# Order of the HGRN state updates and the last value turn in the mixer step schedule

A Trainium2 kernel in raw Bass, reviewed for correctness before it was run.

## The reference

~~~python
import jax, jax.numpy as jnp
from jax import lax
import numpy as np
D_MODEL = 1024
BATCH = 1
SEQ = 512
DEPTH = 2
HGRN_HEADS = 4
HGRN_DIM = 128
HGRN_WIDTH = HGRN_HEADS * HGRN_DIM
CHUNK = 64
ATTN_HEADS = 8
KV_HEADS = 2
HEAD_DIM = 64
ATTN_WIDTH = ATTN_HEADS * HEAD_DIM
KV_WIDTH = KV_HEADS * HEAD_DIM
GROUP = ATTN_HEADS // KV_HEADS
WINDOW = 128
BLOCK = 128
ROPE_THETA = 500000.0
ROPE_DIM = HEAD_DIM // 4
MIX_WIDTH = HGRN_WIDTH + ATTN_WIDTH
IN_SIZES = (HGRN_WIDTH, HGRN_WIDTH, HGRN_WIDTH, HGRN_WIDTH,
            ATTN_WIDTH, KV_WIDTH, KV_WIDTH)
IN_WIDTH = sum(IN_SIZES)
IN_SPLITS = tuple(int(s) for s in np.cumsum(IN_SIZES)[:-1])
D_FF = 2816
N_MOD = 9
EPS = 1e-6
kernel_name = "hymba_hgrn2_swa_sink_macaron_adaln"
def rmsnorm(x, w):
    xf = x.astype(jnp.float32)
    y = xf * lax.rsqrt(jnp.mean(xf * xf, axis=-1, keepdims=True) + EPS)
    return (y * w.astype(jnp.float32)).astype(x.dtype)
def swiglu(h, w_gate, w_up, w_down):
    return (jax.nn.silu(h @ w_gate) * (h @ w_up)) @ w_down
def partial_rope(t, pos):
    inv_freq = ROPE_THETA ** (-jnp.arange(0, ROPE_DIM, 2, dtype=jnp.float32) / ROPE_DIM)
    ang = pos.astype(jnp.float32)[..., None] * inv_freq
    cos = jnp.cos(ang)[:, :, None, :].astype(t.dtype)
    sin = jnp.sin(ang)[:, :, None, :].astype(t.dtype)
    t1 = t[..., : ROPE_DIM // 2]
    t2 = t[..., ROPE_DIM // 2: ROPE_DIM]
    return jnp.concatenate([t1 * cos - t2 * sin, t2 * cos + t1 * sin, t[..., ROPE_DIM:]], axis=-1)
def hgrn2_mixer(q, f_logit, i, g, lb, norm_w):
    B, T, _ = q.shape
    n = T // CHUNK
    dt = q.dtype
    lb = lb.astype(jnp.float32)
    fl = f_logit.astype(jnp.float32)
    log_f = jnp.logaddexp(jnp.log(lb), jnp.log1p(-lb) + jax.nn.log_sigmoid(fl))
    k = (1.0 - lb) * jax.nn.sigmoid(-fl)
    def to_chunks(t):
        return t.astype(jnp.float32).reshape(B, n, CHUNK, HGRN_HEADS, HGRN_DIM).transpose(1, 0, 3, 2, 4)
    qc = to_chunks(q) * (HGRN_DIM ** -0.5)
    kc, vc, gc = to_chunks(k), to_chunks(i), to_chunks(log_f)
    tril = jnp.tril(jnp.ones((CHUNK, CHUNK), dtype=bool))[:, :, None]
    def step(S, inp):
        qx, kx, vx, gx = inp
        b = jnp.cumsum(gx, axis=-2)
        o_inter = jnp.einsum('bhtd,bhde->bhte', qx * jnp.exp(b), S)
        diff = b[:, :, :, None, :] - b[:, :, None, :, :]
        decay = jnp.exp(jnp.where(tril, diff, -jnp.inf))
        att = jnp.einsum('bhtd,bhtsd,bhsd->bhts', qx, decay, kx)
        o_intra = jnp.einsum('bhts,bhse->bhte', att, vx)
        b_last = b[:, :, -1:, :]
        S_new = jnp.exp(b_last[:, :, 0, :])[..., None] * S + jnp.einsum(
            'bhsd,bhse->bhde', kx * jnp.exp(b_last - b), vx)
        return S_new, o_inter + o_intra
    S0 = jnp.zeros((B, HGRN_HEADS, HGRN_DIM, HGRN_DIM), jnp.float32)
    _, o = lax.scan(step, S0, (qc, kc, vc, gc))
    o = o.transpose(1, 0, 3, 2, 4).reshape(B, T, HGRN_HEADS, HGRN_DIM)
    o = rmsnorm(o, norm_w) * jax.nn.silu(g.astype(jnp.float32).reshape(B, T, HGRN_HEADS, HGRN_DIM))
    return o.reshape(B, T, HGRN_WIDTH).astype(dt)
def swa_sink_mixer(q, k, v, pos, q_norm_w, k_norm_w, sinks):
    B, T, _ = q.shape
    nb = T // BLOCK
    dt = q.dtype
    q = partial_rope(rmsnorm(q.reshape(B, T, ATTN_HEADS, HEAD_DIM), q_norm_w), pos)
    k = partial_rope(rmsnorm(k.reshape(B, T, KV_HEADS, HEAD_DIM), k_norm_w), pos)
    v = v.reshape(B, T, KV_HEADS, HEAD_DIM)
    qb = q.reshape(B, nb, BLOCK, KV_HEADS, GROUP, HEAD_DIM)
    def band(t):
        tb = t.reshape(B, nb, BLOCK, KV_HEADS, HEAD_DIM)
        prev = jnp.concatenate([jnp.zeros_like(tb[:, :1]), tb[:, :-1]], axis=1)
        return jnp.concatenate([prev, tb], axis=2)
    kb, vb = band(k), band(v)
    s = jnp.einsum('bnqkgd,bnskd->bkgnqs', qb, kb).astype(jnp.float32) * (HEAD_DIM ** -0.5)
    qi = jnp.arange(BLOCK)[:, None]
    kj = jnp.arange(2 * BLOCK)[None, :] - BLOCK
    delta = qi - kj
    blk = jnp.arange(nb)[:, None, None]
    valid = ((delta >= 0) & (delta < WINDOW))[None] & (blk * BLOCK + kj[None] >= 0)
    s = jnp.where(valid, s, -jnp.inf)
    sink = sinks.astype(jnp.float32).reshape(KV_HEADS, GROUP)[None, :, :, None, None, None]
    m = jnp.maximum(jnp.max(s, axis=-1, keepdims=True), sink)
    p = jnp.exp(s - m)
    p = p / (jnp.sum(p, axis=-1, keepdims=True) + jnp.exp(sink - m))
    o = jnp.einsum('bkgnqs,bnskd->bnqkgd', p, vb.astype(jnp.float32))
    return o.reshape(B, T, ATTN_WIDTH).astype(dt)
def setup_inputs(seed: int = 0) -> dict:
    key = jax.random.key(seed)
    ks = jax.random.split(key, 24)
    nrm = lambda k, shape, s: jax.random.normal(k, shape, jnp.float32) * s
    gain = lambda k, shape: 1.0 + nrm(k, shape, 0.05)
    x = nrm(ks[0], (BATCH, SEQ, D_MODEL), 1.0)
    c = nrm(ks[1], (BATCH, D_MODEL), 1.0)
    positions = (jnp.arange(SEQ, dtype=jnp.int32)[None, :]
                 + jax.random.randint(ks[2], (BATCH, 1), 0, 1024, dtype=jnp.int32))
    return {
        "x": x,
        "c": c,
        "positions": positions,
        "ada_w": nrm(ks[3], (DEPTH, D_MODEL, N_MOD * D_MODEL), 0.5 * D_MODEL ** -0.5),
        "ada_b": nrm(ks[4], (DEPTH, N_MOD * D_MODEL), 0.02),
        "norm_ffn1": gain(ks[5], (DEPTH, D_MODEL)),
        "ffn1_w_gate": nrm(ks[6], (DEPTH, D_MODEL, D_FF), D_MODEL ** -0.5),
        "ffn1_w_up": nrm(ks[7], (DEPTH, D_MODEL, D_FF), D_MODEL ** -0.5),
        "ffn1_w_down": nrm(ks[8], (DEPTH, D_FF, D_MODEL), D_FF ** -0.5),
        "norm_mix": gain(ks[9], (DEPTH, D_MODEL)),
        "w_in": nrm(ks[10], (DEPTH, D_MODEL, IN_WIDTH), D_MODEL ** -0.5),
        "lb_logits": nrm(ks[11], (DEPTH, HGRN_WIDTH), 1.0),
        "hgrn_norm": gain(ks[12], (DEPTH, HGRN_DIM)),
        "q_norm": gain(ks[13], (DEPTH, HEAD_DIM)),
        "k_norm": gain(ks[14], (DEPTH, HEAD_DIM)),
        "sinks": nrm(ks[15], (DEPTH, ATTN_HEADS), 1.0),
        "w_out": nrm(ks[16], (DEPTH, MIX_WIDTH, D_MODEL), MIX_WIDTH ** -0.5),
        "norm_ffn2": gain(ks[17], (DEPTH, D_MODEL)),
        "ffn2_w_gate": nrm(ks[18], (DEPTH, D_MODEL, D_FF), D_MODEL ** -0.5),
        "ffn2_w_up": nrm(ks[19], (DEPTH, D_MODEL, D_FF), D_MODEL ** -0.5),
        "ffn2_w_down": nrm(ks[20], (DEPTH, D_FF, D_MODEL), D_FF ** -0.5),
    }
def reference(x, c, positions, ada_w, ada_b, norm_ffn1, ffn1_w_gate, ffn1_w_up, ffn1_w_down,
              norm_mix, w_in, lb_logits, hgrn_norm, q_norm, k_norm, sinks, w_out,
              norm_ffn2, ffn2_w_gate, ffn2_w_up, ffn2_w_down):
    B = x.shape[0]
    lb_cum = jnp.cumsum(jax.nn.softmax(lb_logits.astype(jnp.float32), axis=0), axis=0)
    lower_bounds = lb_cum - lb_cum[0:1]
    c_act = jax.nn.silu(c)
    for l in range(DEPTH):
        mod = (c_act @ ada_w[l] + ada_b[l]).reshape(B, N_MOD, 1, D_MODEL)
        sh1, sc1, g1, shm, scm, gm, sh2, sc2, g2 = [mod[:, j] for j in range(N_MOD)]
        h = rmsnorm(x, norm_ffn1[l]) * (1.0 + sc1) + sh1
        x = x + 0.5 * g1 * swiglu(h, ffn1_w_gate[l], ffn1_w_up[l], ffn1_w_down[l])
        h = rmsnorm(x, norm_mix[l]) * (1.0 + scm) + shm
        proj = h @ w_in[l]
        hq, hf, hi, hg, aq, ak, av = jnp.split(proj, IN_SPLITS, axis=-1)
        o_hgrn = hgrn2_mixer(hq, hf, hi, hg, lower_bounds[l], hgrn_norm[l])
        o_attn = swa_sink_mixer(aq, ak, av, positions, q_norm[l], k_norm[l], sinks[l])
        x = x + gm * (jnp.concatenate([o_hgrn, o_attn], axis=-1) @ w_out[l])
        h = rmsnorm(x, norm_ffn2[l]) * (1.0 + sc2) + sh2
        x = x + 0.5 * g2 * swiglu(h, ffn2_w_gate[l], ffn2_w_up[l], ffn2_w_down[l])
    return x
_drawn_inputs = setup_inputs
def setup_inputs(seed=0):
    import zlib
    import numpy as np
    out = dict(_drawn_inputs(seed))
    spreads = {}
    factors = {'norm_ffn1': 4.685,
     'hgrn_norm': 5.781,
     'q_norm': 8.0,
     'k_norm': 8.0,
     'sinks': 200.0,
     'norm_ffn2': 5.28}
    for name, (base, spread) in spreads.items():
        noise = np.random.default_rng([zlib.crc32(name.encode()), seed]).standard_normal(out[name].shape)
        drawn = base * np.exp(spread * noise) if base else spread * noise
        out[name] = __import__('jax').numpy.asarray(drawn.astype(out[name].dtype))
    for name, factor in factors.items():
        out[name] = (out[name] * factor).astype(out[name].dtype)
    return out
~~~

## The kernel before

This version deadlocked:

~~~text
DeadlockException: Deadlock detected!
simulate(): machine quiescent with 8 timeline(s) still parked — deadlock:
  core 0 I-1770: parked on SemWait { wait: SyncWait { sync_type: semaphore, id: 159, ant_name: Some("o_done"), wait_mode: sem_ge_reg, wait_value: None, wait_reg: Some("Activation_tmp_1660") }, receive_overhead_ns: 8 }
  core 0 I-1771: parked on DeviceAcquire { device: Engine { engine: Activation, component: WAIT_STAGE }, role: OTHER, parts: DeviceParts { mask: 65535, mode: 0 } }
  core 0 I-1773: parked on DeviceAcquire { device: Engine { engine: Activation, component: WAIT_STAGE }, role: OTHER, parts: DeviceParts { mask: 65535, mode: 0 } }
  core 0 I-4274: parked on SemWait { wait: SyncWait { sync_type: semaphore, id: 150, ant_name: Some("turn_read"), wait_mode: sem_ge_reg, wait_value: None, wait_reg: Some("PE_tmp_4270") }, receive_overhead_ns: 12 }
  core 0 I-7021: parked on SemWait { wait: SyncWait { sync_type: semaphore, id: 157, ant_name: Some("upd_done"), wait_mode: sem_ge_reg, wait_value: None, wait_reg: Some("DVE_tmp_6889") }, receive_overhead_ns: 7 }
  core 0 I-7023: parked on DeviceAcquire { device: Engine { engine: DVE, component: WAIT_STAGE }, role: OTHER, parts: DeviceParts { mask: 65535, mode: 0 } }
  core 0 I-7918: parked on SemWait { wait: SyncWait { sync_type: semaphore, id: 96, ant_name: Some("barrier_Pool_Activation_PE_DVE_SP_gather"), wait_mode: sem_ge_imm, wait_value: Some(4), wait_reg: None }, receive_overhead_ns: 8 }
[cut]
~~~

Parts that the change does not touch are left out, as marked.

~~~python
from contextlib import ExitStack
import numpy as np
import concourse.bass as bass
from concourse import mybir
ALU = mybir.AluOpType
ACT = mybir.ActivationFunctionType
F32 = mybir.dt.float32
F32R = mybir.dt.float32r
I32 = mybir.dt.int32
AX_X = mybir.AxisListType.X
P = 128
DEPTH = 2
D = 1024
T = 512
KD = D // P
NT = T // P
F = 2816
FT = F // P
HH, HD = 4, 128
AH, KVH, AD = 8, 2, 64
QK = AH + KVH
ROPE_HALF = AD // 8
ROPE_THETA = 500000.0
N_MOD = 9
EPS = 1e-6
IN_TILES = 22
LEVELS = 7
NEG = -1e30
TWO_PI = float(2 * np.pi)
TWO_PI_PARTS = (6.28125, 4058 / 2.0 ** 21, 3.0199159795074593e-07)
PI_BELOW = 3.1415925
MAGIC = 1.5 * 2.0 ** 23
GU = 2 * FT
DN = 2 * KD
HALF = FT // 2
P_GU1, P_DN1 = 0, GU
P_IN = P_DN1 + DN
P_OUT = P_IN + IN_TILES
P_GU2 = P_OUT + KD
P_DN2 = P_GU2 + GU
PANELS = P_DN2 + DN
WIDE = HALF * P
C_ADAB, C_NORM = 0, N_MOD * KD
C_LB = C_NORM + 3 * KD
C_HNORM = C_LB + HH
C_C = C_HNORM + 1
N_COLS = C_C + KD
ADA_RING = 4
ADA_EARLY = 2
ADA_ITERATIONS = (10, 4, 4)
ADA_FIRST = (0, 10, 14)
ADA_UNITS = 18
assert ADA_UNITS == 2 * N_MOD and ADA_UNITS - ADA_FIRST[2] == 2 * ADA_EARLY
ADA_SHARE = ((0, 3), (3, 6), (6, 8), (8, 8))
IN_ORDER = [4, 5, 6, 7, 0, 1, 2, 3, 16, 17, 18, 19, 20, 21, 8, 9, 10, 11, 12, 13, 14, 15]
K_F, K_Q, K_V, K_G, K_AQ, K_AK, K_AV = "f", "q", "v", "g", "aq", "ak", "av"
KINDS = [K_Q] * 4 + [K_F] * 4 + [K_V] * 4 + [K_G] * 4 + [K_AQ] * 4 + [K_AK, K_AV]
TURNED = (K_V, K_AQ, K_AK, K_AV)
TURN_OF = {}
for _i, _c in enumerate(IN_ORDER):
    if KINDS[_c] in TURNED:
        TURN_OF[_i] = len(TURN_OF)
TURNS = len(TURN_OF)
A_UNITS = 4 * NT
def attention_at(u):
    steps = []
    if 0 <= u - 1 < A_UNITS:
        steps += [("prob", u - 1)]
    if 0 <= u - 2 < A_UNITS:
        steps += [("weigh", u - 2)]
    if u < A_UNITS:
        steps += [("score", u)]
        if u % 4 == 3:
            steps += [("sink", u // 4)]
    if u >= 2 and (u - 2) % 4 == 3:
        steps += [("anorm", (u - 2) // 4)]
    return steps
MIX_STEPS = []
for _i in range(8):
    MIX_STEPS += [("prod", (_i, 0)), ("prod", (_i, 1)), ("split", _i), ("read", _i)]
    if _i == 4:
        MIX_STEPS += [("ones", 0)]
MIX_STEPS += [("prod", (8, 0)), ("diag", 0), ("build", 0), ("prod", (8, 1)), ("diag", 1), ("extend", 0)]
for _v in range(LEVELS):
    _i = 9 + _v
    MIX_STEPS += [("read", _i - 1), ("level", (_v, 0)), ("split", _i - 1), ("prod", (_i, 0))]
    if _v + 1 < LEVELS:
        MIX_STEPS += [("build", _v + 1)]
    MIX_STEPS += [("turn", _i - 1), ("level", (_v, 1))]
    if _v + 1 < LEVELS:
        MIX_STEPS += [("extend", _v + 1)]
    if _i == 14:
        MIX_STEPS += [("asq", _n) for _n in range(NT)] + [("aroot", 0)]
    MIX_STEPS += [("prod", (_i, 1))]
MIX_STEPS += [("read", 15), ("split", 15), ("sides", 0), ("prod", (16, 0)), ("turn", 15), ("rotate", 0), ("key", 0),
              ("key", 1), ("prod", (16, 1)), ("key", 2), ("key", 3)]
MIX_STEPS += [("read", 16), ("split", 16)] + [("flip", _j) for _j in range(QK // 2)]
MIX_STEPS += [("prod", (17, 0)), ("turn", 16), ("update", 0), ("update", 1)] + attention_at(0)
MIX_STEPS += [("prod", (17, 1)), ("update", 2), ("update", 3)]
_u = 1
for _i in range(18, IN_TILES):
    MIX_STEPS += [("read", _i - 1), ("split", _i - 1)]
    if _i == 18:
        MIX_STEPS += [("turn", 17)]
    if _i < 20:
        MIX_STEPS += [("hout", 2 * (_i - 18))]
    MIX_STEPS += attention_at(_u) + [("prod", (_i, 0))]
    if _i < 20:
        MIX_STEPS += [("hout", 2 * (_i - 18) + 1)]
    MIX_STEPS += attention_at(_u + 1)
    if _i == IN_TILES - 1:
        MIX_STEPS += [("hms", 0)]
    MIX_STEPS += [("prod", (_i, 1))] + attention_at(_u + 2)
    _u += 3
MIX_STEPS += [("read", IN_TILES - 1), ("split", IN_TILES - 1), ("gate", 0)]
for _h in range(HH):
    MIX_STEPS += attention_at(_u) + [("hnorm", _h)]
    _u += 1
while _u < A_UNITS + 2:
    MIX_STEPS += attention_at(_u)
    _u += 1
MIX_STEPS += [("back", _j) for _j in range(4)]
K_IDENT, K_INVF, K_ONE, K_PER_D, K_PER_H, K_EPS = 0, 128, 136, 137, 138, 139
K_COLS = 140
def constants():
    c = np.zeros((P, K_COLS), np.float32)
    c[:, K_IDENT:K_IDENT + P] = np.eye(P)
    q, k = np.arange(P)[:, None], np.arange(2 * P)[None, :] - P
    amask = np.where((q - k >= 0) & (q - k < P), 0.0, NEG).astype(np.float32)
    rope = np.arange(0, 2 * ROPE_HALF, 2, dtype=np.float32) / np.float32(2 * ROPE_HALF)
    c[:, K_INVF:K_INVF + ROPE_HALF] = np.float32(ROPE_THETA) ** (-rope)
    c[:, K_ONE], c[:, K_PER_D], c[:, K_PER_H], c[:, K_EPS] = 1.0, 1.0 / D, 1.0 / HD, EPS
    s, t = np.arange(P)[:, None], np.arange(P)[None, :]
    masks = [(((s ^ t) >> v) == 1) & (t > s) for v in range(LEVELS)]
    return c, amask, np.concatenate(masks, axis=1).astype(np.int32)
def trunk_kernel(nc, a, out):
    ctx = ExitStack()
    with ctx:
        place = [16512]
        def sb(name, shape, dt=F32, at=None):
            n = int(np.prod(shape[1:])) * 4
            off = place[0] if at is None else at
            if at is None:
                place[0] += (n + 31) // 32 * 32
            return nc.alloc_sbuf_tensor_at(name, shape, dt, offset=off)
        UNIT = T * 4
        x = sb("x", [P, KD, T])
        h_hi = sb("h_hi", [P, KD, T], F32R)
        h_lo_at = place[0]
        h_lo = sb("h_lo", [P, KD, T], F32R)
        raw = sb("raw", [P, 2, WIDE])
        w_hi = sb("w_hi", [P, 2, WIDE], F32R)
        w_lo = sb("w_lo", [P, 2, WIDE], F32R)
        ada_at = place[0]
        ada_raw = sb("ada_raw", [P, ADA_RING, T])
        ada_acc = sb("ada_acc", [P, T])
        ada_rest = sb("ada_rest", [P, T])
        region = place[0]
        place[0] += 2 * FT * UNIT
        hid_hi = sb("hid_hi", [P, FT, T], F32R, at=region)
        hid_lo = sb("hid_lo", [P, FT, T], F32R, at=region + FT * UNIT)
        tmp_at = place[0]
        sil = sb("sil", [P, 2, T])
        hidf = sb("hidf", [P, 2, T])
        sq = sb("sq", [P, 2, T])
        root = sb("root", [P, NT])
        inv = sb("inv", [P, NT])
        o_root = sb("o_root", [P, HH * NT])
        o_inv = sb("o_inv", [P, HH * NT])
        ssum = sb("ssum", [P, T])
        const = sb("const", [P, K_COLS])
        lmask = sb("lmask", [P, LEVELS, P], I32)
        qkw = sb("qkw", [P, QK, AD])
        cols = sb("cols", [P, DEPTH, N_COLS])
        lower = sb("lower", [P, DEPTH, HH])
        one_minus_lower = sb("one_minus_lower", [P, DEPTH, HH])
        mod = sb("mod", [P, N_MOD * KD])
        scale_col = sb("scale_col", [P, KD])
        gate_col = sb("gate_col", [P, KD])
        cact = sb("cact", [P, KD])
        sin_t = sb("sin_t", [P, NT, ROPE_HALF])
        cos_t = sb("cos_t", [P, NT, ROPE_HALF])
        sinks = sb("sinks", [P, DEPTH, AH])
        minus_sinks = sb("minus_sinks", [P, DEPTH, AH])
        ident_r = sb("ident_r", [P, P], F32R)
        amask_r = sb("amask_r", [P, 2 * P], F32R)
        a_ss = sb("a_ss", [P, NT, QK])
        a_max = sb("a_max", [P, 2, 2])
        a_negmax = sb("a_negmax", [P, 2, AH])
        a_sink = sb("a_sink", [P, 2, AH])
        a_den = sb("a_den", [P, 2, AH])
        assert place[0] <= 229344, place[0]
        y_h = sb("y_h", [P, KD, T], F32, at=h_lo_at)
        def unit(name, shape, first):
            return sb(name, shape, F32, at=region + first * UNIT)
        x_rows = unit("x_rows", [P, NT, D], 0)
        col_rows = unit("col_rows", [P, DEPTH, P], 8)
        rope_tmp = unit("rope_tmp", [P, 4, NT, ROPE_HALF], 9)
        pos_i = sb("pos_i", [P, NT], I32, at=region + 10 * UNIT)
        pos_f = unit("pos_f", [P, NT], 11)
        lb_tmp = sb("lb_tmp", [P, 4 + DEPTH, HH], F32, at=region + 11 * UNIT + 64)
        amask = sb("amask", [P, 2 * P], F32, at=region + 11 * UNIT + 512)
        ada_first = unit("ada_first", [P, KD, 2 * D], 12)
        ada_sum = sb("ada_sum", [P, 2 * D], F32, at=ada_at)
        q_t = unit("q_t", [P, HH, T], 0)
        f_t = unit("f_t", [P, HH, T], 4)
        k_t = unit("k_t", [P, HH, T], 8)
        v_n = unit("v_n", [P, HH, NT, P], 12)
        g_t = unit("g_t", [P, HH, T], 16)
        aqk = unit("aqk", [P, NT, QK, AD], 20)
        a_v = unit("a_v", [P, NT, KVH, AD], 25)
        suf = unit("suf", [P, HH, T], 26)
        kq = unit("kq", [P, 2, HH, T], 30)
        att = unit("att", [P, HH, T], 38)
        evac = unit("evac", [P, 2, T], 42)
        state = unit("state", [P, HH, NT, P], 0)
        key_n = unit("key_n", [P, HH, NT, P], 26)
        o_n = unit("o_n", [P, HH, T], 4)
        o_sq = unit("o_sq", [P, HH, T], 8)
        o_mix = sb("o_mix", [P, 2, T], F32, at=tmp_at + 4 * UNIT)
        aq_t = sb("aq_t", [P, 4, T], F32, at=ada_at)
        ak_t = sb("ak_t", [P, T], F32, at=ada_at + 4 * UNIT)
        probs = sb("probs", [P, 2, 2, 2 * P], F32, at=tmp_at)
        pt = sb("pt", [P, 2, 4, P], F32, at=tmp_at + 2 * UNIT)
        a_out = unit("a_out", [P, NT, AH * AD], 20)
        a_sq = sb("a_sq", [P, QK, AD], F32, at=tmp_at)
        a_rot = sb("a_rot", [P, 4, NT * QK * ROPE_HALF], F32, at=tmp_at + 2 * UNIT)
        y_r = unit("y_r", [P, KD, T], 0)
        bank = [ctx.enter_context(nc.psum_tensor(f"bank{i}", [P, T], F32)) for i in range(8)]
        ident = const[:, K_IDENT:K_IDENT + P]
        per_d, per_h = const[:, K_PER_D:K_PER_D + 1], const[:, K_PER_H:K_PER_H + 1]
        eps = const[:, K_EPS:K_EPS + 1]
        one = const[:, K_ONE:K_ONE + 1]
        def sem(name):
            return ctx.enter_context(nc.semaphore(name))
        setup_in = sem("setup_in")
        setup_pe = sem("setup_pe")
        setup_cols = sem("setup_cols")
        setup_step = sem("setup_step")
        setup_act = sem("setup_act")
        angles = sem("angles")
        raw_in = [sem("raw_in0"), sem("raw_in1")]
        hi_ready = sem("hi_ready")
        lo_ready = sem("lo_ready")
        panel_used = sem("panel_used")
        x_in = sem("x_in")
        lmask_in = sem("lmask_in")
        first_in = [sem(f"first_in{k}") for k in range(KD)]
        first_step = sem("first_step")
        ada_in = [sem(f"ada_in{i}") for i in range(ADA_RING)]
        ada_step = sem("ada_step")
        ada_cols = sem("ada_cols")
        mod_ready = sem("mod_ready")
        silu_done = sem("silu_done")
        hid_done = sem("hid_done")
        hid_hi_done = sem("hid_hi_done")
        hid_lo_done = sem("hid_lo_done")
        setup_x = sem("setup_x")
        x_done = sem("x_done")
        sq_done = sem("sq_done")
        sum_done = sem("sum_done")
        sum_zero = sem("sum_zero")
        ms_done = sem("ms_done")
        root_done = sem("root_done")
        inv_done = sem("inv_done")
        rstd_done = sem("rstd_done")
        xn_done = sem("xn_done")
        y_done = sem("y_done")
        h_hi_done = sem("h_hi_done")
        h_lo_done = sem("h_lo_done")
        gate_col_done = sem("gate_col_done")
        cols_done = sem("cols_done")
        in_read = sem("in_read")
        turn_done = sem("turn_done")
        turn_read = sem("turn_read")
        gates_ready = sem("gates_ready")
        att_done = sem("att_done")
        att_read = sem("att_read")
        kq_ready = sem("kq_ready")
        key_done = sem("key_done")
        key_read = sem("key_read")
        upd_done = sem("upd_done")
        state_done = sem("state_done")
        o_done = sem("o_done")
        osq_done = sem("osq_done")
        oms_done = sem("oms_done")
        oroot_done = sem("oroot_done")
        oinv_done = sem("oinv_done")
        orstd_done = sem("orstd_done")
        aroot_done = sem("aroot_done")
        omix_done = sem("omix_done")
        mix_hi = sem("mix_hi")
        mix_lo = sem("mix_lo")
        asq_done = sem("asq_done")
        asq_read = sem("asq_read")
        rot_done = sem("rot_done")
        at_done = sem("at_done")
        at_read = sem("at_read")
        score_done = sem("score_done")
        max_done = sem("max_done")
        exp_done = sem("exp_done")
        sink_arg = sem("sink_arg")
        sink_exp = sem("sink_exp")
        pt_done = sem("pt_done")
# ... lines 305 to 316 left out
        STARTS = [(lo_ready, 2), (panel_used, 2), (ada_step, ADA_RING), (silu_done, 2), (hid_done, 2), (x_done, 2),
# ... lines 318 to 335 left out
        N_SETUP = 2 + DEPTH * 7 + 2
        UNITS = HH * (LEVELS + 1)
        STEPS = 55
# ... lines 339 to 436 left out
        def _(act):
# ... lines 438 to 499 left out
            def mixers(l):
# ... lines 501 to 570 left out
                do = dict(split=split_, read=read, key=key, hout=hout, gate=gate, hnorm=hnorm, asq=asq, aroot=aroot,
                          flip=flip, score=score_, sink=sink, prob=prob, back=back)
                for what, n in MIX_STEPS:
                    if what in do:
                        do[what](n)
# ... lines 576 to 591 left out
        def _(pe):
# ... lines 593 to 669 left out
            def mixers(l):
                def prod(at):
                    i, part = at
                    if part == 0:
# ... lines 674 to 676 left out
                    product(bank[i % 2][:], i % 2, KD, h_hi, h_lo, ready=ready, part=(part * KD // 2, (part + 1) * KD // 2))
                def turn(i):
                    e = TURN_OF[i]
                    pe.wait_ge(in_read, l * IN_TILES + i + 3)
# ... lines 681 to 701 left out
                def key(h):
# ... lines 703 to 709 left out
                    mm.then_inc(key_done, 1)
                def update(h):
                    pe.wait_ge(turn_read, l * TURNS + TURN_OF[IN_ORDER.index(8 + h)] + 2)
                    pe.wait_ge(key_read, l * HH + max(h, 2 + h % 2) + 1)
# ... lines 714 to 792 left out
                def back(j):
# ... lines 794 to 800 left out
                    mm.then_inc(back_done, 1)
                do = dict(prod=prod, turn=turn, diag=diag, level=level, key=key, update=update, hout=hout, hms=hms,
                          hnorm=hnorm, flip=flip, score=score_, prob=prob, weigh=weigh, back=back)
                for what, n in MIX_STEPS:
                    if what in do:
                        do[what](n)
# ... lines 807 to 827 left out
        def _(dve):
# ... lines 829 to 1018 left out
            def mixers(l):
# ... lines 1020 to 1028 left out
                def read(i):
                    kind, c = KINDS[IN_ORDER[i]], IN_ORDER[i] % 4
                    if kind == K_F:
# ... lines 1032 to 1035 left out
                        if c == HH - 1:
                            ins.then_inc(gates_ready, 1)
                def turn(i):
                    kind, c, e = KINDS[IN_ORDER[i]], IN_ORDER[i] % 4, TURN_OF[i]
                    dve.wait_ge(turn_done, l * TURNS + e + 3)
# ... lines 1041 to 1084 left out
                def sides(_):
                    tt(kq[:, 0], k_t[:], suf[:], ALU.mult).then_inc(kq_ready, 1)
                    tt(kq[:, 1], q_t[:], f_t[:], ALU.mult).then_inc(kq_ready, 1)
                def update(h):
                    dve.wait_ge(kq_ready, (l + 1) * (LEVELS + 2))
                    dve.wait_ge(upd_done, l * HH + h + 1)
# ... lines 1091 to 1154 left out
                def back(j):
                    dve.wait_ge(amix_hi, l * 4 + j + 1)
                    tt(h_lo[:, HH + j, :], bank[2 + j % 2][:], h_hi[:, HH + j, :], ALU.subtract).then_inc(amix_lo, 1)
                do = dict(split=split_, read=read, turn=turn, ones=ones, diag=diag, build=build, extend=extend, level=level,
                          sides=sides, update=update, gate=gate, hnorm=hnorm, asq=asq, rotate=rotate, score=score_,
                          sink=sink, anorm=anorm, back=back)
                for what, n in MIX_STEPS:
                    if what in do:
                        do[what](n)
# ... lines 1164 to 1178 left out
INPUTS = ["x", "c", "positions", "ada_w", "ada_b", "norm_ffn1", "ffn1_w_gate", "ffn1_w_up", "ffn1_w_down", "norm_mix",
          "w_in", "lb_logits", "hgrn_norm", "q_norm", "k_norm", "sinks", "w_out", "norm_ffn2", "ffn2_w_gate",
          "ffn2_w_up", "ffn2_w_down"]
def kernel(**inputs):
# ... lines 1183 to 1187 left out
    aps = {name: nc.dram_tensor(name, v.shape, mybir.dt.from_np(v.dtype), kind="ExternalInput").ap()
           for name, v in arrays.items()}
    out = nc.dram_tensor("out", (1, T, D), F32, kind="ExternalOutput").ap()
# ... lines 1191 to 1193 left out
~~~

## The change

PE, DVE and ACT walk one list, MIX_STEPS, so that projection products, transposes ("turns"), HGRN state updates and windowed attention interleave within a layer. The change takes the state update of head 3 out of the group that follows the second half of product 17. It puts that update directly after the turn of tile 17, which brings head 3's values into row layout. The PE then has the head's values when it forms key-times-value, while heads 0 to 2 keep their early places and attention still starts during product 17.

~~~diff
--- before.py
+++ after.py
@@ -95,14 +95,14 @@
 MIX_STEPS += [("read", 15), ("split", 15), ("sides", 0), ("prod", (16, 0)), ("turn", 15), ("rotate", 0), ("key", 0),
               ("key", 1), ("prod", (16, 1)), ("key", 2), ("key", 3)]
 MIX_STEPS += [("read", 16), ("split", 16)] + [("flip", _j) for _j in range(QK // 2)]
 MIX_STEPS += [("prod", (17, 0)), ("turn", 16), ("update", 0), ("update", 1)] + attention_at(0)
-MIX_STEPS += [("prod", (17, 1)), ("update", 2), ("update", 3)]
+MIX_STEPS += [("prod", (17, 1)), ("update", 2)]
 _u = 1
 for _i in range(18, IN_TILES):
     MIX_STEPS += [("read", _i - 1), ("split", _i - 1)]
     if _i == 18:
-        MIX_STEPS += [("turn", 17)]
+        MIX_STEPS += [("turn", 17), ("update", 3)]
     if _i < 20:
         MIX_STEPS += [("hout", 2 * (_i - 18))]
     MIX_STEPS += attention_at(_u) + [("prod", (_i, 0))]
     if _i < 20:
~~~

## The check

The check is the build for the chip, then a run in the instruction-level simulator with its race detector on. The run must end, and the outputs must be finite and agree with the reference within bounds. The ways it can end:

A. it passes
B. a data race: two accesses to the same memory (SBUF, PSUM or DRAM) that nothing orders, a PSUM bank conflict among them
C. a semaphore race: a wait that different increments can meet, or an increment or clear that is not ordered with a wait and can change what the wait sees
D. deadlock or hang: instructions wait on each other for ever, whether the build finds the cycle, the simulator stops, or the run times out
E. NaN or inf turns up in an output or on the way
F. wrong values: finite, but they differ from the reference by more than the check allows
G. a read of memory that was never written or still holds another tile's data, or an access out of bounds
H. the build refuses the kernel: no space, an operand or instruction that the hardware rules do not allow, or a check of the builder such as low-precision accumulation
I. the chip stops the program with an error

## The review, before the run

**The earlier stop.** `IN_ORDER` puts V tiles 8..11 at positions 14..17, so `TURN_OF` gives them 6, 7, 8 and 9, and `TURNS` is 10. PE `update(h)` waits for `turn_read >= l*TURNS + TURN_OF[IN_ORDER.index(8 + h)] + 2`. For h = 3 in layer 0 that is 11.

The `+ 2` fits a semaphore that starts at 1, meaning one turn bank. Before the change nine turns were read, giving 10, and the tenth stood later in the PE's own order. That matches the report: PE parked on `turn_read`, DVE on `upd_done`, ACT on `o_done` in `hout`.

**New order.** The list now runs `prod(17,1)`, `update 2`, `read 17`, `split 17`, `turn 17`, `update 3`, `hout 0`.
- PE `turn(17)` needs `in_read >= l*22 + 20`, which `read(17)` supplies. ACT was already past that step when the earlier version stopped.
- If the turn bank is guarded in the usual way, `turn(17)` needs `turn_read` at 10, which holds.
- DVE `turn(17)` waits for `turn_done` at 12 (start 2, ten turns) and takes `turn_read` to 11.
- PE `update(3)` passes at 11, and its `key_read >= 4` was met by the four keys.
- DVE `update(3)` waits for `upd_done` at 4, and PE has then issued four updates.
- ACT takes no part in `turn` or `update`, so its `hout(0)` only waits for PE.

Layer 1 adds 10 to `turn_read` and 4 to `upd_done` and `key_read`. Update 3 then waits for 21, which is 1 + 20. No drift.

**Other updates.** Heads 0, 1 and 2 need turns 6, 7 and 8. `("turn", 16)`, which is turn 8, precedes `update 0`. Safe.

**Rest of the schedule.** The three `do` tables walk the same list, so a cycle among these engines needs a wait on a later step, or waits on each other inside one step.
- `attention_at(u)` issues prob u-1, weigh u-2 and score u, and places `sink` and `anorm` after the units they need.
- The loops cover u = 0 to 17 once each: 1..12 beside the products, 13..16 beside `hnorm`, then 17.
- `hout 0..3` follow all four updates, and `hms` follows all `hout`.
- `hnorm` follows `gate`, and `back` comes last.

No step visibly waits on a later one.

**Memory.**
- `v_n[3]` is written by DVE `turn(17)` and read by PE `update(3)`; the `turn_read` wait orders them.
- `state` lies over `q_t`. DVE `update` first waits for `kq_ready` at `(l + 1) * (LEVELS + 2)`, so both products in `sides` have finished reading.
- `key_n` lies over `suf`, which `sides` also reads. Its guard is in the ACT part and unchanged.
- The two `evac` slots agree with `turn_done` starting at 2.

**PSUM.** The Trainium skill's PSUM page says that two engines on one bank and quadrant at once are a collision, so new neighbours matter. The term `max(h, 2 + h % 2)` suggests that keys and updates share two banks by head parity. Update 3 then follows update 1's bank, which DVE emptied earlier.

Turn 17 now falls between updates 2 and 3. This would matter only if a turn used an update bank. Turn 16 directly before update 0, and per-head rather than all-turn waits, argue against that. A later reuse of the turn bank by PE is safer now, because PE itself waits for the last turn's read before going on.

**Least trust.** PE `hout` and its bank guard, which are left out. DVE's read of update 3 now comes after its read of turn 17, close to `hout(0)` and `hout(1)`. If `hout` reuses an update bank and relied on `turn_read` to imply the update reads, it would race. A `state_done` wait in the pattern of `update` closes this. The attention tail of this schedule also lies beyond the point where the earlier version stopped.

**Numerics and shapes.** No operand, scale or mask changes, and each step still occurs once. Instruction legality and SBUF space are unchanged.

Chances: A 0.68, B 0.12, C 0.02, D 0.08, E 0.01, F 0.05, G 0.02, H 0.01, I 0.01.

Forecast: A.

## The result

The version passed the check.

## Why

**What the two runs decide.** They differ only in where `("update", 3)` stands. The earlier one stopped with PE on `turn_read`, DVE on `upd_done` and ACT on `o_done`; this one passed.

In the earlier list `("update", 3)` stood before `("turn", 17)`, and PE, DVE and ACT each walk that list in order. PE was the waiter at update 3. Its holder was the DVE read of turn 17, later in DVE's order and also dependent on a PE turn later in PE's order. DVE could not get there, because its own update 3 came first and waited for `upd_done` from PE's update 3. ACT, which has neither `turn` nor `update`, ran on to a wait for PE's output. The three parked waits fit this.

**The count.** Positions 14 to 17 of `IN_ORDER` hold tiles 8 to 11, so `TURN_OF` gives them 6 to 9. In layer 0 the line `pe.wait_ge(turn_read, l * TURNS + TURN_OF[IN_ORDER.index(8 + h)] + 2)` asks for 8, 9, 10 and 11. Before turn 17, nine turns (8 to 16) have been read. With a start of 1, which the `+ 2` implies, the semaphore stands at 10: enough for heads 0 to 2, one short for head 3. With turn 17 ahead of update 3 it reaches 11. Layer 1 adds `TURNS`, that is 10, and ten turns per layer supply them.

**Turn 17 can run.** PE waits for `in_read` at `l * IN_TILES + i + 3`, which is 20 in layer 0. Eighteen reads, 0 to 17, on a start of 2 give 20, and `("read", 17)` stands before `("turn", 17)`. DVE waits for `turn_done` at 12: ten turns on a start of 2.

**`v_n` for head 3.** The same `turn_read` wait orders DVE's write before PE's read. With `+ 1` instead of `+ 2`, update 3 would pass at 10, and PE could read head 3's rows before DVE had written them (not run).

**Key and update banks.** `pe.wait_ge(key_read, l * HH + max(h, 2 + h % 2) + 1)` asks for 3, 4, 3, 4 and so fits two banks shared by head parity. All four keys precede the updates in the list. For update 3 the new order adds something: `turn_read` reaches 11 only through DVE's turn 17, which stands after DVE's update 2. PE's update 3 therefore starts after DVE has gone past its updates 0 to 2.

**`state` over `q_t`.** DVE's update waits for `kq_ready` at `(l + 1) * (LEVELS + 2)`, so both products of `sides` are finished before head states overwrite `q_t`. The move does not touch this.

**Place in front of `hout`.** Update 3 still precedes `hout` 0. Placing it after the `hout` step that needs head 3's state would make another backward wait; this was not run.

**Not settled.** The start values, the increments of `turn_read` and `upd_done`, and the bank guards of `turn`, `update` and `hout` are in lines left out; that DVE's `turn` raises `turn_read` once per turn is inferred. That starts are 1 and 2 is inferred from the wait offsets. The report gives no register values and names no step. The pass shows that no race was found; it does not show which line protects each bank.

## On a chip

The pass rests on the simulator's ordering and race detector; nothing shown is a chip run, so timing and fp32r numerics on hardware stay open. The Trainium skill's PSUM page says that two engines on one bank and quadrant at once raise an error and can return wrong data.

## The review in hindsight

The review was right. The deciding step was the count under "The earlier stop": update 3 asks for 11, nine turns give 10, "and the tenth stood later in the PE's own order". It then replayed the new order for PE, DVE and ACT and checked the drift into layer 1, which shows that this cycle is gone, given the start values it inferred.

One point was left weaker than the printed code allows. "Update 3 then follows update 1's bank, which DVE emptied earlier" names no wait. The order gives one: `turn_read` at 11 comes from DVE's turn 17, which stands behind DVE's update 2. That argument does not settle the worry about turn 17 falling between updates 2 and 3: it places PE's update 3, not PE's turn 17, behind DVE's earlier updates, and the turn's bank is in lines left out.

The doubt kept for `hout` concerned lines that are left out, and was stated as such.

## What to carry to other kernels

When several engines walk one shared step list, check that every wait can be met by what runs outside the list, by a step that stands earlier in it, or by a part of the same step that does not itself wait for this one; a wait met only by a later step can stop them all. After moving a step, take the wait's target as a number, add the increments that precede it in the list to the semaphore's start value, and repeat for the next layer. Then look at what the moved step now newly follows: a wait it already has may order other buffers too.
